# A change to a kernel

A Trainium2 kernel in Tile. Each change is traced through the code before it is run; then its result is given, and at the end why.

## The inputs

From the reference program:

~~~python
D_MODEL = 2048
BATCH = 1
SEQ = 256
DEPTH = 2
N_MEM = 256
EPS = 1e-6
SC_WIDTH = 1024
SC_KERNEL = 3
SSD_HEADS = 32
SSD_HEAD_DIM = 64
SSD_WIDTH = SSD_HEADS * SSD_HEAD_DIM
SSD_STATE = 128
SSD_GROUPS = 4
SSD_CONV = 4
SSD_CHUNK = 128
SSD_CONV_DIM = SSD_WIDTH + 2 * SSD_GROUPS * SSD_STATE
DT_MIN = 0.001
DT_MAX = 0.1
MLA_HEADS = 16
MLA_Q_RANK = 768
MLA_KV_RANK = 512
MLA_NOPE = 128
MLA_ROPE = 64
MLA_V = 128
MLA_WIDTH = MLA_HEADS * MLA_V
ROPE_THETA = 10000.0
Q_BLOCK = 128
MEM_HEADS = 4
MEM_HEAD_DIM = 128
MEM_WIDTH = MEM_HEADS * MEM_HEAD_DIM
EVEN_SPLITS = (SC_WIDTH, SC_WIDTH, SC_WIDTH, SC_WIDTH,
               SSD_WIDTH, SSD_CONV_DIM, SSD_HEADS, MEM_WIDTH, MEM_WIDTH)
EVEN_IN = sum(EVEN_SPLITS)
EVEN_OUT = SC_WIDTH + SSD_WIDTH + MEM_WIDTH
ODD_SPLITS = (MLA_Q_RANK, MLA_KV_RANK, MLA_ROPE, MLA_WIDTH, MEM_WIDTH, MEM_WIDTH)
ODD_IN = sum(ODD_SPLITS)
ODD_OUT = MLA_WIDTH + MEM_WIDTH
kernel_name = "hybrid_shortconv_ssd_mla_memory"
~~~

The reference program's inputs, by name, type and shape:

~~~text
x: float32 [1, 256, 2048]
mem: float32 [1, 256, 2048]
positions: int32 [1, 256]
mem_norm_w: float32 [2048]
norm0_w: float32 [2048]
w_in0: float32 [2048, 10272]
sc_conv_w: float32 [3, 1024]
ssd_conv_w: float32 [4, 3072]
ssd_conv_b: float32 [3072]
ssd_dt_bias: float32 [32]
ssd_a_log: float32 [32]
ssd_d: float32 [32]
ssd_norm_w: float32 [2048]
mem_k0: float32 [2048, 512]
mem_v0: float32 [2048, 512]
w_out0: float32 [3584, 2048]
norm1_w: float32 [2048]
w_in1: float32 [2048, 4416]
mla_q_norm_w: float32 [768]
mla_kv_norm_w: float32 [512]
mla_w_uq: float32 [768, 3072]
mla_w_ukv: float32 [512, 4096]
mem_k1: float32 [2048, 512]
mem_v1: float32 [2048, 512]
w_out1: float32 [2560, 2048]
final_norm_w: float32 [2048]
~~~

## The kernel

This version passes the check below. Parts that the changes do not touch are left out, as marked.

~~~python
from contextlib import ExitStack
import numpy as np
import concourse.bass as bass
import concourse.tile as tile
from concourse import mybir
from concourse.masks import make_identity
from concourse._compat import with_exitstack
F32 = mybir.dt.float32
F32R = mybir.dt.float32r
BF16 = mybir.dt.bfloat16
I32 = mybir.dt.int32
AF = mybir.ActivationFunctionType
ALU = mybir.AluOpType
AX = mybir.AxisListType
P = 128
T = 256
D = 2048
EPS = 1e-6
NEG = -1.0e30
MAGIC = 12582912.0
SPLIT_AHEAD = 2
RAMP = 1
LOAD_AHEAD = 2
SUB = 1024
RAW = 2048
N_SLOTS = 47
N_FIRST = 2
X_LOAD = 8
N_WARM = 17
O_LATE = 12
O_TURN = 8
CN_LAG = 2
CK_LAG = 3
PCB_LAG = 4
MQ_LAG = 2
MS_LAG = 3
MP_LAG = 2
KN_LAG = 2
SM_LAG = 3
PV_LAG = 3
DT_LAG = 3
XS_LAG = 4
XS_BUFS = 3
M_BUFS = 2
YP_LAG = 2
PG_LAG = 3
XD_BUFS = 2
HP_SPLIT = 1
HP_EV = 200
_COLS = {}
_NCOL = 0
# ... lines 52 to 55 left out
_SSD_B = 16
_SSD_C = 20
def _inv_2pi_pieces():
    from fractions import Fraction
    pi = Fraction(31415926535897932384626433832795028841971693993751, 10 ** 49)
    c = 1 / (2 * pi)
    out = []
    e = 14
    for _ in range(5):
        q = int(c * 2 ** e)
        out.append(float(Fraction(q, 2 ** e)))
        c -= Fraction(q, 2 ** e)
        e += 12
    return out
class _Stream:
    def __init__(self, nc, pool, raw_bufs, w_bufs):
        self.nc, self.pool, self.raw_bufs, self.w_bufs = nc, pool, raw_bufs, w_bufs
        self.units, self.subs, self.raws = [], [], []
        self.n_load = self.n_split = 0
    def add(self, src, step, kts, mm, post, name, sub=SUB, pack=False):
        n = src.shape[1]
        assert n == step * kts
        ui = len(self.units)
        first = len(self.subs)
        off = 0
        while off < n:
            ln = min(RAW, n - off)
            ri = len(self.raws)
            self.raws.append(dict(src=src[:, off:off + ln], n=ln, name=f"{name}r{off}"))
            so = 0
            while so < ln:
                sl = min(sub, ln - so)
                self.subs.append(dict(raw=ri, off=so, n=sl, k0=(off + so) // step, step=step, pack=pack,
                                      name=f"{name}_{off + so}"))
                so += sl
            off += ln
        self.units.append(dict(first=first, last=len(self.subs), kts=kts, mm=mm, post=post, name=name))
    def _load(self, upto):
        while self.n_load < min(upto, len(self.raws)):
            r = self.raws[self.n_load]
            if self.n_load < N_FIRST:
                r["t"] = []
            else:
                t = self.pool.tile([P, RAW], F32, name=f"raw_{r['name']}", tag="raw", bufs=self.raw_bufs)
                r["t"] = [t[:, c:c + 512] for c in range(0, r["n"], 512)]
                r["all"] = t
            if self.n_load < 8:
                step = 512 if self.n_load < N_FIRST else 1024
                for c in range(0, r["n"], step):
                    at = self.n_load * RAW + c
                    if at % 1024 == 0:
                        self.hook(at // 1024)
                    if self.n_load < N_FIRST:
                        r["t"].append(self.slot(f"raw_{r['name']}_{c}"))
                        to = r["t"][-1]
                    else:
                        to = t[:, c:c + step]
                    self.tc.keep_in_program_order(
                        (self.nc.scalar if at == 0 else self.nc.sync).dma_start(to, r["src"][:, c:c + step]))
                    if at == 0:
                        self.first()
            else:
                self.nc.sync.dma_start(t[:, :r["n"]], r["src"])
            self.n_load += 1
    def _split(self, upto):
        while self.n_split < min(upto, len(self.subs)):
            s = self.subs[self.n_split]
            self._load(s["raw"] + 1)
            n = s["n"]
            raw = self.raws[s["raw"]]
            if "all" in raw:
                src = raw["all"][:, s["off"]:s["off"] + n]
            h = self.pool.tile([P, SUB], F32R, name=f"wh_{s['name']}", tag="wh", bufs=self.w_bufs)
            if s["pack"]:
                hv = h[:, :2 * n].rearrange("p (k e c) -> p k e c", e=2, c=s["step"])
                sv = src.rearrange("p (k c) -> p k c", c=s["step"])
                self.nc.scalar.copy(hv[:, :, 0], sv)
                self.nc.vector.tensor_tensor(hv[:, :, 1], sv, hv.bitcast(F32)[:, :, 0], ALU.subtract)
                s["h"], s["l"], s["w"] = h, h, 2 * s["step"]
                self.n_split += 1
                continue
            s["w"] = s["step"]
            l = self.pool.tile([P, SUB], F32R, name=f"wl_{s['name']}", tag="wl", bufs=self.w_bufs)
            if self.n_split < 16:
                self.between(self.n_split)
            step = n if "all" in raw else 512
            for c in range(0, n, step):
                e = slice(c, c + step)
                part = src[:, e] if "all" in raw else raw["t"][(s["off"] + c) // 512]
                with self.tc.high_priority(HP_SPLIT):
                    i1 = self.nc.scalar.copy(h[:, e], part)
                    i2 = self.nc.vector.tensor_tensor(l[:, e], part, h.bitcast(F32)[:, e], ALU.subtract)
                if self.n_split < 16:
                    self.tc.keep_in_program_order(i1)
                    self.tc.keep_in_program_order(i2)
            s["h"], s["l"] = h, l
            self.n_split += 1
    def prefetch(self):
        self._load(LOAD_AHEAD)
    def run(self):
        live = []
        for u in self.units:
            acc, lows = None, []
            for si in range(u["first"], u["last"]):
                s = self.subs[si]
                self._split(si + 1 + min(SPLIT_AHEAD, max(si - RAMP, 0)))
                self._load(s["raw"] + 1 + LOAD_AHEAD + max(N_FIRST - s["raw"], 0))
                st = s["w"]
                part = [(k, k == 0, k == u["kts"] - 1, s["h"][:, kk * st:(kk + 1) * st], s["l"][:, kk * st:(kk + 1) * st])
                        for kk, k in enumerate(range(s["k0"], s["k0"] + s["n"] // s["step"]))]
                if hasattr(u["mm"], "many"):
                    acc = u["mm"].high(acc, part)
                    lows += part
                    if (si - u["first"]) % 2 == 0 and si + 1 < u["last"]:
                        continue
                    if len(lows) > len(part):
                        live = [g for g in live if next(g, self) is not self]
                    u["mm"].low(acc, lows)
                    lows = []
                else:
                    for one in part:
                        acc = u["mm"](acc, *one)
                live = [g for g in live if next(g, self) is not self]
            g = u["post"](acc)
            if g is not None and next(g, self) is not self:
                live.append(g)
        while live:
            live = [g for g in live if next(g, self) is not self]
@with_exitstack
def trunk_kernel(ctx, tc, a, out):
    nc = tc.nc
    V, A, G, PE = nc.vector, nc.scalar, nc.gpsimd, nc.tensor
    cst = ctx.enter_context(tc.tile_pool(name="cst", bufs=1))
    slot = ctx.enter_context(tc.tile_pool(name="slot", bufs=N_SLOTS))
    wp = ctx.enter_context(tc.tile_pool(name="wp", bufs=1))
    tp = ctx.enter_context(tc.tile_pool(name="tp", bufs=2))
    pmm = ctx.enter_context(tc.tile_pool(name="pmm", bufs=3, space=bass.MemoryType.PSUM))
    pat = ctx.enter_context(tc.tile_pool(name="pat", bufs=3, space=bass.MemoryType.PSUM))
    pyy = ctx.enter_context(tc.tile_pool(name="pyy", bufs=2, space=bass.MemoryType.PSUM))
    def S(name, dt=F32):
        return slot.tile([P, 512], dt, name=name, tag="s")
    def tmp(name, tag, bufs=2, shape=(P, T), dt=F32):
        return tp.tile(list(shape), dt, name=name, tag=tag, bufs=bufs)
    stream = _Stream(nc, wp, 3, 4)
    stream.tc = tc
    stream.slot = S
    ups = []
    for i in range(3):
        u_ = cst.tile([P, T + 4], F32, name=f"up{i}")
        G.memset(u_[:, 0:3], 0.0)
        ups.append(u_)
    def next_up():
        ups.append(ups.pop(0))
        return ups[-1]
    warm = cst.tile([P, 1], F32, name="warm")
    V.memset(warm, 0.0)
    wz = cst.tile([P, P], BF16, name="wz")
    V.memset(wz, 0.0)
    wps = pat.tile([P, 2, P], F32, name="warm_ps", tag="at")
    for _ in range(N_WARM):
        PE.matmul(wps, wz, wz.unsqueeze(1).to_broadcast([P, 2, P]), start=True, stop=True)
    cols = cst.tile([P, _NCOL], F32, name="cols")
    stream.first = lambda: tc.keep_in_program_order(A.activation(warm, warm, AF.Tanh))
    def col(name, i=0, n=P):
        if name in ("cv_w", "cv_b"):
            i += _COLS[name] - _COLS["cv_w"]
            return half[:, i:i + 1]
        return cols[:n, _COLS[name] + i:_COLS[name] + i + 1]
    c0 = _COLS["cv_w"]
    half = cst.tile([P, 120], F32, name="half")
    ident = cst.tile([P, P], F32, name="ident")
    make_identity(nc, ident)
    ones = cst.tile([P, P], F32, name="ones")
    G.memset(ones, 1.0)
    dbc = cst.tile([P, 32], F32, name="dbc")
    mask_qk = cst.tile([P, T], F32, name="mask_qk")
    G.memset(mask_qk, 0.0)
    G.affine_select(out=mask_qk[:, P:T], in_=mask_qk[:, P:T], compare_op=ALU.is_ge, fill=-NEG, base=0,
                    pattern=[[-1, P]], channel_multiplier=1)
    sel = cst.tile([64, 32], F32, name="sel")
    for i in range(2):
        G.tensor_copy(sel[i * 32:(i + 1) * 32], ident[i * 32:(i + 1) * 32, i * 32:(i + 1) * 32])
    tri = cst.tile([P, P], F32, name="tri")
    G.affine_select(out=tri, in_=ones, compare_op=ALU.is_ge, fill=0.0, base=0, pattern=[[1, P]], channel_multiplier=-1)
    ea = cst.tile([P, 64], F32, name="ea")
    dram = ctx.enter_context(tc.tile_pool(name="dram", bufs=1, space=bass.MemoryType.DRAM))
    acd = dram.tile([32, T], F32, name="acd")
    x1d = [dram.tile([P, 4 * T], F32, name=f"x1d{g}") for g in range(4)]
    def rsqrt(ssq, n, out):
# ... lines 245 to 253 left out
        for i in range(3):
            V.tensor_tensor(f, y, y, ALU.mult)
            V.scalar_tensor_tensor(f, f, -0.5, v, ALU.mult, ALU.mult)
            nxt = out if i == 2 else tmp("ny", "ny", 3, (P, 4))[:, :m]
            V.scalar_tensor_tensor(nxt, f, 1.5, y, ALU.add, ALU.mult)
            y = nxt
    def rcol(accs, n, name):
        pc = pat.tile([P, 2], F32, name=f"{name}_pc", tag="at")
        for i in range(2):
            for k, acc in enumerate(accs):
                PE.matmul(pc[:, i:i + 1], acc[:, i * P:(i + 1) * P], ones[:, 0:1], start=k == 0, stop=k == len(accs) - 1)
        r = tmp(f"{name}_r", "rcol", 3, (P, 2))
        rsqrt(pc, n, r)
        return r
    def rbcast(r, name, tag="rb", bufs=2):
        pb = pat.tile([P, T], F32, name=f"{name}_pb", tag="at")
        for i in range(2):
            dg = tmp("dg", "dg", 2, (P, P))
            V.tensor_scalar(dg, ident, r[:, i:i + 1], None, ALU.mult)
            PE.matmul(pb[:, i * P:(i + 1) * P], ones, dg, start=True, stop=True)
        rb = tmp(name, tag, bufs)
        A.copy(rb, pb)
        return rb
    def rfull(accs, n, name, tag="rb", bufs=2, spread=True, by=None):
        ps = pat.tile([P, T], F32, name=f"{name}_ss", tag="at")
        for k, acc in enumerate(accs):
            PE.matmul(ps, ones, acc, start=k == 0, stop=k == len(accs) - 1)
        out = tmp(name, tag, bufs)
        vf = S(f"{name}_vf")
        v, f = vf[:, 0:T], vf[:, T:2 * T]
        yi = S(f"{name}_yi", I32)[:, 0:T]
        if by is None:
            V.tensor_scalar(v, ps, 1.0 / n, EPS, ALU.mult, ALU.add)
        else:
            V.scalar_tensor_tensor(v, ps, 1.0 / n, by[1], ALU.mult, ALU.mult)
            V.tensor_scalar(v, v, EPS, None, ALU.add)
# ... lines 290 to 293 left out
        for i in range(3):
# ... lines 295 to 299 left out
            y = out
        if by is not None:
            V.tensor_tensor(out, out, by[0], ALU.mult)
        return out
    def hl(dst, src):
        A.copy(dst[:, 0:T], src)
        V.tensor_tensor(dst[:, T:2 * T], src, dst.bitcast(F32)[:, 0:T], ALU.subtract)
    def mm3(ps, lhs, rhs, start, stop):
        PE.matmul(ps, lhs[0], rhs[0], start=start, stop=False)
        PE.matmul(ps, lhs[0], rhs[1], start=False, stop=False)
        PE.matmul(ps, lhs[1], rhs[0], start=False, stop=stop)
    def split(src, h, l):
        A.copy(h, src)
        V.tensor_tensor(l, src, h.bitcast(F32), ALU.subtract)
        return h, l
    class mm_st:
        def __init__(self, x):
            self.x = x
        many = True
        def high(self, ps, part):
            if ps is None:
                ps = pmm.tile([P, 512], F32, name="ps_mm", tag="mm")
            for k, first, last, wh, wl in part:
                PE.matmul(ps, wh, self.x[k], start=first, stop=False)
            return ps
        def low(self, ps, part):
            for k, first, last, wh, wl in part:
                PE.matmul(ps[:, 0:T], wl, self.x[k][:, 0:T], start=False, stop=last)
    def mm_tm(x):
        def f(ps, k, first, last, wh, wl):
            if ps is None:
                ps = [pmm.tile([P, 512], F32, name=f"ps_tm{i}", tag="mm") for i in range(2)]
            for i in range(2):
                h, l = x[k][:, i * P:(i + 1) * P], x[k][:, T + i * P:T + (i + 1) * P]
                PE.matmul(ps[i], h, wh, start=first, stop=False)
                PE.matmul(ps[i], h, wl, start=False, stop=False)
                PE.matmul(ps[i], l, wh, start=False, stop=last)
            return ps
        return f
    def ev(ps, dst, m=P, scale=None):
        s1 = tmp("s1", "s1", 3)
        with tc.high_priority(HP_EV):
            if scale is None:
                A.copy(s1[:m], ps[:m, T:2 * T])
                V.tensor_tensor(dst, ps[:m, 0:T], s1[:m], ALU.add)
            else:
                A.mul(s1[:m], ps[:m, T:2 * T], scale)
                V.scalar_tensor_tensor(dst, ps[:m, 0:T], scale, s1[:m], ALU.mult, ALU.add)
    def silu(zh, name, dst=None):
        th = tmp(f"{name}_th", "th", 2)
        A.activation(th, zh, AF.Tanh)
        zs = tmp(name, "zs", 2) if dst is None else dst
        V.scalar_tensor_tensor(zs, th, 1.0, zh, ALU.add, ALU.mult)
        return zs
    memx = []
    x0 = []
    def mem_tile(k):
        return memx[(k + 1) // 2][:, (k + 1) % 2 * T:((k + 1) % 2 + 1) * T] if k else memx[0][:, 0:T]
    def load_mem(k):
        if k == 0 or k % 2 == 1:
            memx.append(S(f"memx{len(memx)}"))
        if k == 0:
            dst, src = memx[0][:, 0:T + 16], a["mem0"]
        elif k < 3 or k == 15:
            dst, src = mem_tile(k), a["memT"][:, (k - 1) * T:k * T]
        elif k % 2 == 1:
            dst, src = memx[-1], a["memT"][:, (k - 1) * T:(k + 1) * T]
        else:
            return
        tc.keep_in_program_order(nc.sync.dma_start(dst, src))
    stream.hook = load_mem
    stream.between = lambda k: memHL[k]
    def load_x():
        tc.keep_in_program_order(A.dma_start(cols, a["cols"]))
        G.tensor_scalar(half, cols[:, c0:c0 + 120], 0.5, None, ALU.mult)
        tc.keep_in_program_order(A.dma_start(dbc, a["ssd_d"].partition_broadcast(P)))
        for c in range(2):
            tc.keep_in_program_order(A.dma_start(ea[:, c * 32:(c + 1) * 32], a["a_log"].partition_broadcast(P)))
        for i in range(8):
            x0.append(S(f"x0_{i}"))
            nc.sync.dma_start(x0[i], a["xT"][:, 2 * i * T:(2 * i + 2) * T])
    class _Lazy:
        def __init__(self, make):
            self.t, self.make = [], make
        def __getitem__(self, k):
            while len(self.t) <= k:
                self.t.append(self.make(len(self.t)))
            return self.t[k]
    st = {}
# ... lines 389 to 413 left out
    def x_square():
        tc.keep_in_program_order(A.activation(ea, ea, AF.Exp))
        acc = S("xacc")
        for i in range(8):
            if i == 0:
                A.square(acc, x0[i])
            else:
                sq = S("sq2")
                A.square(sq, x0[i])
                V.tensor_tensor(acc, acc, sq, ALU.add)
        st["xacc"] = acc
    def x_norm():
        acc = st["xacc"]
        st["r0"] = yield from rfull([acc[:, 0:T], acc[:, T:2 * T]], D, "r0b")
    def x_split():
        r0 = st["r0"]
        for k in range(16):
            hn = tmp("hn", "hn", 2)
            V.scalar_tensor_tensor(hn, x0[k // 2][:, (k % 2) * T:(k % 2 + 1) * T], col("g0", k), r0, ALU.mult, ALU.mult)
            hh = S(f"h{k}", F32R)
            hl(hh, hn)
            hHL.append(hh)
            if k % 4 == 3:
                yield
    def rope_tables():
        rs_ = [S(f"rp{i}") for i in range(3)]
        R_ = lambda i: rs_[i // 2][:, (i % 2) * T:(i % 2 + 1) * T]
# ... lines 441 to 468 left out
        for _ in range(4):
            yield
        sn = cst.tile([P, T], F32, name="sinT")
        cs_ = cst.tile([P, T], F32, name="cosT")
# ... lines 473 to 480 left out
    def mem_norm():
        acc = st["macc"]
        rc = rcol([acc[:, 0:T], acc[:, T:2 * T]], D, "rmc")
        st["rmc"] = rc
        yield
        st["rm"] = rbcast(rc, "rm", "rm", 1)
    def put_k(l, j, ps):
        k = kT[l, j // 2][:, (j % 2) * T:(j % 2 + 1) * T]
        ev(ps, k)
        return k
# ... lines 491 to 494 left out
        ks = [put_k(0, j, ps) for j, ps in enumerate(pss[0])]
# ... lines 496 to 506 left out
    def post_k1(j):
        def f(ps):
            k = put_k(1, j, ps)
            V.tensor_tensor(k, k, st["rm"], ALU.mult)
        return f
    def post_v1(ps):
        for i in range(2):
            with tc.high_priority(HP_EV):
                A.mul(vm[1][i], ps[i], st["rmc"][:, i:i + 1])
    def mm_kv0(pss, k, first, last, wh, wl):
        if pss is None:
            pss = ([(pyy if i < 2 else pat).tile([P, 512], F32, name=f"ps_k0{i}", tag="py" if i < 2 else "at")
                    for i in range(4)], None)
        for i in range(4):
            PE.matmul(pss[0][i], wh[:, i * P:(i + 1) * P], memHL[k], start=first, stop=False)
        for i in range(4):
            PE.matmul(pss[0][i][:, 0:T], wl[:, i * P:(i + 1) * P], memHL[k][:, 0:T], start=False, stop=last)
        if k == X_LOAD:
            load_x()
        return pss[0], mm_tm(memHL)(pss[1], k, first, last, wh[:, 512:], wl[:, 512:])
    stream.add(a["wkv0"], 1024, 16, mm_kv0, post_kv0, "wkv0")
    for j in range(4):
        stream.add(a["wk1"][j], P, 16, mm_st(memHL), post_k1(j), f"wk1_{j}")
    stream.add(a["wv1"][0], 512, 16, mm_tm(memHL), post_v1, "wv1")
    yHL = {}
    def mm_pk(x, m):
        def f(ps, k, first, last, w, _):
            if ps is None:
                ps = pmm.tile([P, 512], F32, name="ps_pk", tag="mm")
            PE.matmul(ps[:2 * m], w, x[k], start=first, stop=last)
            return ps
        return f
    def post_dt(ps):
# ... lines 540 to 543 left out
        pv = pat.tile([P, 64], F32, name="pt_dt", tag="at")
        for c in range(2):
            PE.matmul(pv[:, c * 32:(c + 1) * 32], v[:, c * P:(c + 1) * P], sel, start=True, stop=True)
        W_ = lambda n: tmp(n, n, 1, (P, 64))
        v = W_("dt_v")
        A.copy(v, pv)
        na = W_("dt_n")
        V.scalar_tensor_tensor(na, v, -1.0, v, ALU.mult, ALU.min)
        u = W_("dt_u")
        A.activation(u, na, AF.Exp)
# ... lines 554 to 564 left out
        dtt = cst.tile([P, 128], F32, name="dtt")
# ... lines 566 to 568 left out
        for _ in range(DT_LAG):
            yield
        pa = pat.tile([P, 96], F32, name="pa_dt", tag="at")
        PE.matmul(pa[:, 0:64], tri, dA, start=True, stop=True)
        PE.matmul(pa[:, 64:96], ones, dA[:, 0:32], start=True, stop=True)
        ac = cst.tile([P, 64], F32, name="acum")
        A.copy(ac, pa[:, 0:64])
# ... lines 576 to 580 left out
        st["ac"], st["dtt"] = ac, dtt
        yield
        pt = pat.tile([32, T], F32, name="pt_ac", tag="at")
        for c in range(2):
            PE.transpose(pt[:, c * P:(c + 1) * P], ac[:, c * 32:(c + 1) * 32], ident)
        acT = tmp("acT", "dtv", 1, (32, T))
        A.copy(acT, pt)
        A.dma_start(acd, acT)
    def load_bc(j):
        t = tmp("acb", "acb", 3, (P, 2, 2, P))
        nc.sync.dma_start(t.rearrange("p h c q -> p (h c q)"),
                          acd[2 * j:2 * j + 2, :].rearrange("h t -> (h t)").unsqueeze(0).partition_broadcast(P))
        st["bc", j] = t
    def conv(up, j, taps, wname, dst, bias=None):
        if bias is None:
            V.tensor_scalar(dst, up[:, taps - 1:taps - 1 + T], col(wname, j * taps + taps - 1), None, ALU.mult)
        else:
            V.tensor_scalar(dst, up[:, taps - 1:taps - 1 + T], col(wname, j * taps + taps - 1), bias, ALU.mult, ALU.add)
        for t in range(taps - 2, -1, -1):
            V.scalar_tensor_tensor(dst, up[:, t:t + T], col(wname, j * taps + t), dst, ALU.mult, ALU.add)
    def conv_silu(ps, j, dst):
        up = next_up()
        ev(ps, up[:, 3:3 + T])
        c = tmp("cv", "ta", 2)
        conv(up, j, 4, "cv_w", c, col("cv_b", j))
        th = tmp("cth", "th", 2)
        A.activation(th, c, AF.Tanh)
        V.scalar_tensor_tensor(dst, th, 1.0, c, ALU.add, ALU.mult)
    Bt, Ct, cbT = {}, {}, {}
    def post_B(g):
        def f(ps):
            if g % 2 == 0:
                Bt[g] = S(f"Bt{g}")
                Bt[g + 1] = Bt[g][:, T:2 * T]
                Bt[g] = Bt[g][:, 0:T]
            conv_silu(ps, _SSD_B + g, Bt[g])
        return f
    def post_C(g):
        def f(ps):
            if g % 2 == 0:
                Ct[g] = S(f"Ct{g}")
                Ct[g + 1] = Ct[g][:, T:2 * T]
                Ct[g] = Ct[g][:, 0:T]
            cbT[g] = S(f"cbT{g}")[:, 0:384]
            if g >= 2:
                load_bc(g - 2)
            conv_silu(ps, _SSD_C + g, Ct[g])
            for _ in range(PCB_LAG):
                yield
            pc = pat.tile([P, 3, P], F32, name="pcb", tag="at")
            PE.matmul(pc[:, 0:2].rearrange("p c q -> p (c q)"), Bt[g][:, 0:P], Ct[g], start=True, stop=True)
            PE.matmul(pc[:, 2], Bt[g][:, P:T], Ct[g][:, P:T], start=True, stop=True)
            cb = cbT[g].rearrange("p (c q) -> p c q", c=3)
            A.copy(cb[:, 1], pc[:, 1])
            for c in (0, 2):
                V.tensor_tensor(cb[:, c], pc[:, c], tri, ALU.mult)
        return f
    def post_xs(j):
        def f(ps):
            g, jj = j // 4, j % 4
            if jj == 0:
                st["py"] = [pyy.tile([P, 512], F32, name=f"py{g}_{c}", tag="py") for c in range(2)]
                st["xsd"] = [S(f"xsd{g}_{c}") for c in range(2)]
                st["xe"] = S(f"xe{g}")
            py, xsd, xe = st["py"], st["xsd"], st["xe"]
            xs = tmp("xs", "xs", XS_BUFS)
            conv_silu(ps, j, xs)
            dtt = st["dtt"]
            bcq = st["bc", j]
            for hh in range(2):
                h = 2 * j + hh
                for c in range(2):
                    A.activation(bcq[:, hh, c], bcq[:, hh, c], AF.Relu, bias=st["ac"][:, c * 32 + h:c * 32 + h + 1],
                                 scale=-1.0)
            m = tmp("m", "m", M_BUFS, (P, 2, T))
            A.activation(m.rearrange("p h t -> p (h t)"), bcq.rearrange("p h c q -> p (h c q)"), AF.Exp, scale=-1.0)
            m4 = m.rearrange("p h (c q) -> p h c q", c=2)
            cb = cbT[g].rearrange("p (c q) -> p c q", c=3)[:, 0:3:2, :]
            G.tensor_tensor(m4, m4, cb.unsqueeze(1).to_broadcast([P, 2, 2, P]), ALU.mult)
            if j + 2 < 16:
                load_bc(j + 2)
            for _ in range(XS_LAG):
                yield
            pt = pat.tile([P, 2, 2, 64], F32, name="ptx", tag="at")
            for c in range(2):
                PE.transpose(pt[:, c].rearrange("p h d -> p (h d)"), xs[:, c * P:(c + 1) * P], ident)
            xd = tmp("xd", "xd", XD_BUFS, (P, 2, 2, 64))
            bc = lambda ap: ap.unsqueeze(2).to_broadcast([P, 2, 64])
            for c in range(2):
                V.tensor_tensor(xd[:, c], pt[:, c], bc(dtt[:, c * 32 + 2 * j:c * 32 + 2 * j + 2]), ALU.mult)
                V.tensor_tensor(xsd[c][:, jj * P:(jj + 1) * P].rearrange("p (h d) -> p h d", h=2), pt[:, c],
                                bc(dbc[:, 2 * j:2 * j + 2]), ALU.mult)
            V.tensor_tensor(xe[:, jj * P:(jj + 1) * P].rearrange("p (h d) -> p h d", h=2), pt[:, 0],
                            bc(dtt[:, 64 + 2 * j:64 + 2 * j + 2]), ALU.mult)
            for _ in range(YP_LAG):
                yield
            for hh in range(2):
                o = slice(jj * P + hh * 64, jj * P + hh * 64 + 64)
                for c in range(2):
                    PE.matmul(py[c][:, o], m[:, hh, c * P:(c + 1) * P], xd[:, c, hh, :], start=True, stop=True)
            if jj == 3:
                yo = pat.tile([P, 8, 64], F32, name="pyo", tag="at")
                PE.matmul(yo.rearrange("p h d -> p (h d)"), cbT[g][:, P:2 * P], xe, start=True, stop=True)
                yo_ = S(f"yo{g}")
                V.tensor_tensor(yo_.rearrange("p (h d) -> p h d", h=8), yo,
                                dtt[:, 96 + 8 * g:104 + 8 * g].unsqueeze(2).to_broadcast([P, 8, 64]), ALU.mult)
                G.tensor_tensor(xsd[1], xsd[1], yo_, ALU.add)
        return f
    def post_z(g):
        def f(ps):
            py, xsd = st["py"], st["xsd"]
            zs = []
            for c in range(2):
                th = S("zth")
                A.activation(th, ps[c], AF.Tanh, scale=0.5)
                V.scalar_tensor_tensor(th, th, 1.0, ps[c], ALU.add, ALU.mult)
                zs.append(th)
            yield
            yield
            ssq_ = tmp("gss", "gss", 2, (P, 2))
            hp = tc.high_priority(HP_EV)
            hp.__enter__()
            for c in range(2):
                V.tensor_tensor(xsd[c], py[c], xsd[c], ALU.add)
                V.scalar_tensor_tensor(xsd[c], xsd[c], 0.5, zs[c], ALU.mult, ALU.mult)
                A.activation(zs[c], xsd[c], AF.Square, accum_out=ssq_[:, c:c + 1])
            rg = tmp("grg", "grg", 2, (P, 2))
            rsqrt(ssq_, 512, rg)
            for c in range(2):
                V.tensor_scalar(xsd[c], xsd[c], rg[:, c:c + 1], None, ALU.mult)
            hp.__exit__(None, None, None)
            for _ in range(PG_LAG):
                yield
            for i in range(2):
                pt = pat.tile([P, 2, T], F32, name="ptg", tag="at")
                for e in range(2):
                    for c in range(2):
                        PE.transpose(pt[:, e, c * P:(c + 1) * P], xsd[c][:, (2 * i + e) * P:(2 * i + e + 1) * P], ident)
                for e in range(2):
                    jj = 4 * g + 2 * i + e
                    t = S(f"yb{jj}", F32R)
                    yHL[jj] = t
                    A.activation(t[:, 0:T], pt[:, e], AF.Copy, scale=col("ssd_g", jj))
                    V.scalar_tensor_tensor(t[:, T:2 * T], pt[:, e], col("ssd_g", jj), t.bitcast(F32)[:, 0:T],
                                           ALU.mult, ALU.subtract)
        return f
    def attn_mem(l, j, q, key):
        ks = tmp("memkHL", "acb", 3, (P, 512), F32R)
        kh = split(kT[l, j // 2][:, (j % 2) * T:(j % 2 + 1) * T], ks[:, 0:T], ks[:, T:2 * T])
        qs = tmp("memqHL", "acb", 3, (P, 512), F32R)
        qh = split(q, qs[:, 0:T], qs[:, T:2 * T])
        for _ in range(MQ_LAG):
            yield
        ps = pat.tile([P, 2, T], F32, name="ps_s", tag="at")
        for i in range(2):
            b = slice(i * P, (i + 1) * P)
            mm3(ps[:, i], (qh[0][:, b], qh[1][:, b]), kh, True, True)
        nm = tmp("nm", "nm", 2, (P, 2))
        hp = tc.high_priority(HP_EV)
        hp.__enter__()
        V.tensor_reduce(nm, ps, AX.X, ALU.max, negate=True)
        p = S("p").rearrange("p (i t) -> p i t", t=T)
        sm = tmp("sm", "sm", 2, (P, 2))
        for i in range(2):
            A.activation(p[:, i], ps[:, i], AF.Exp, bias=nm[:, i:i + 1], accum_out=sm[:, i:i + 1])
        V.reciprocal(sm, sm)
        for i in range(2):
            V.tensor_scalar(p[:, i], p[:, i], sm[:, i:i + 1], None, ALU.mult)
        hp.__exit__(None, None, None)
        for _ in range(MS_LAG):
            yield
        pt = pat.tile([P, 2, T], F32, name="ps_pt", tag="at")
        for i in range(2):
            for b in range(2):
                PE.transpose(pt[:, b, i * P:(i + 1) * P], p[:, i, b * P:(b + 1) * P], ident)
        vs = tmp("memvHL", "m", M_BUFS, (P, 2, 2, P), F32R)
        vh = [split(vm[l][b][:, j * P:(j + 1) * P], vs[:, 0, b], vs[:, 1, b]) for b in range(2)]
        pT = [S(f"pT{e}", F32R) for e in range(2)]
        ph = split(pt.rearrange("p b q -> p (b q)"), *pT)
        for _ in range(MP_LAG):
            yield
        po = pyy.tile([P, T], F32, name="po", tag="py")
        for b in range(2):
            c = slice(b * T, (b + 1) * T)
            mm3(po, vh[b], (ph[0][:, c], ph[1][:, c]), b == 0, b == 1)
        y = tmp("ym", "hn", 2)
        V.tensor_tensor(y, po, st["zm", key], ALU.mult)
        yHL[key] = S(f"y{key}", F32R)
        hl(yHL[key], y)
    MS = 128 ** -0.5
    def post_mq0(j):
        def f(ps):
            q = tmp("q", "q", 3)
            ev(ps, q, scale=MS)
            yield
            yield from attn_mem(0, j, q, 16 + j)
        return f
    def post_mz0(j):
        def f(ps):
            zh = tmp("zh", "zh", 2)
            ev(ps, zh, scale=0.5)
            st["zm", 16 + j] = silu(zh, "zs")
        return f
    def post_scv(j):
        def f(ps):
            v = tmp("scv", "xs", XS_BUFS)
            ev(ps, v)
            st["scv"] = v
            if j == 0:
                yield from rope_tables()
        return f
    def post_scc(ps):
        c = tmp("scc", "ta", 2)
        ev(ps, c)
        up = next_up()
        V.tensor_tensor(up[:, 3:3 + T], c, st["scv"], ALU.mult)
        st["up"] = up[:, 1:]
    def post_scb(j):
        def f(ps):
            b = tmp("scb", "ta", 2)
            ev(ps, b)
            cv = tmp("sccv", "yd", 2)
            conv(st["up"], j, 3, "sc_w", cv)
            V.tensor_tensor(cv, cv, b, ALU.mult)
            st["scy"] = cv
        return f
    def post_scz(j):
        def f(ps):
            zh = tmp("zh", "zh", 2)
            ev(ps, zh, scale=0.5)
            zs = silu(zh, "zs")
            t = tmp("sct", "hn", 2)
            V.tensor_tensor(t, st["scy"], zs, ALU.mult)
            yHL[20 + j] = S(f"ya{j}", F32R)
            hl(yHL[20 + j], t)
        return f
# ... lines 817 to 835 left out
    h1 = []
    def post_x1(j):
        def f(ps):
            if j % 4 == 0:
                st["xr"] = [S(f"xr{j}_{i}") for i in range(2)]
                for i in range(2):
                    nc.sync.dma_start(st["xr"][i], a["xT"][:, (j + 2 * i) * T:(j + 2 * i + 2) * T])
            x = st["xr"][(j % 4) // 2][:, (j % 2) * T:(j % 2 + 1) * T]
            with tc.high_priority(HP_EV):
                V.tensor_tensor(x, ps[:, 0:T], x, ALU.add)
                V.tensor_tensor(x, ps[:, T:2 * T], x, ALU.add)
            hh = S(f"h1_{j}", F32R)
            A.activation(hh[:, 0:T], x, AF.Copy, scale=col("g1", j))
            V.scalar_tensor_tensor(hh[:, T:2 * T], x, col("g1", j), hh.bitcast(F32)[:, 0:T], ALU.mult, ALU.subtract)
            h1.append(hh)
            if j % 2 == 1:
                A.dma_start(x1d[j // 4][:, (j % 4 - 1) * T:(j % 4 + 1) * T], st["xr"][(j % 4) // 2])
            if j == 0:
                st["xacc"] = tmp("x1acc", "gacc", 2)
                A.square(st["xacc"], x)
            else:
                sq = tmp("sq", "sq", 2)
                A.square(sq, x)
                G.tensor_tensor(st["xacc"], st["xacc"], sq, ALU.add)
            if j == 15:
                yield
                st["r1"] = yield from rfull([st["xacc"]], D, "r1", "rm", 1, False)
        return f
    class _Y:
        def __getitem__(self, k):
            return yHL[k]
    for j in range(16):
        stream.add(a["w_out0"][j], P, 28, mm_st(_Y()), post_x1(j), f"wo0_{j}")
    def evr(ps, dst, m=P, scale=None):
        t = tmp("evr", "ta", 2)
        ev(ps, t[:m], m, scale)
        G.tensor_tensor(dst, t[:m], st["r1"][:m], ALU.mult)
    cHL = {"q": [], "kv": []}
    def post_c(which, j, n, gname):
        def f(ps):
            if j % 2 == 0:
                st["cr", which, j // 2] = S(f"cr{which}{j}")
            c = st["cr", which, j // 2][:, (j % 2) * T:(j % 2 + 1) * T]
            ev(ps, c)
            if j == 0:
                st["cacc"] = tmp("cacc", "gacc", 2)
                A.square(st["cacc"], c)
            else:
                sq = tmp("sq", "sq", 2)
                A.square(sq, c)
                G.tensor_tensor(st["cacc"], st["cacc"], sq, ALU.add)
            if j == n - 1:
                acc = st["cacc"]
                for _ in range(CN_LAG if n == 6 else CK_LAG):
                    yield
                if which == "q":
                    st["r1sq"] = S("r1sq")[:, 0:T]
                    V.tensor_tensor(st["r1sq"], st["r1"], st["r1"], ALU.mult)
                r = yield from rfull([acc], n * P, "rc", by=(st["r1"], st["r1sq"]))
                for i in range(n):
                    t = tmp("ct", "hn", 2)
                    V.scalar_tensor_tensor(t, st["cr", which, i // 2][:, (i % 2) * T:(i % 2 + 1) * T], col(gname, i), r,
                                           ALU.mult, ALU.mult)
                    hh = S(f"c{which}HL{i}", F32R)
                    hl(hh, t)
                    cHL[which].append(hh)
        return f
    def rope(src, dst):
        t = tmp("rop", "yd", 2)
        for i in range(4):
            A.copy(t[i * 32:(i + 1) * 32], src[(i ^ 1) * 32:(i ^ 1) * 32 + 32])
        V.tensor_tensor(t, t, st["sin"], ALU.mult)
        u = tmp("rop2", "gacc", 2)
        G.tensor_tensor(u, src, st["cos"], ALU.mult)
        G.tensor_tensor(dst, t, u, ALU.add)
    def post_kr(ps):
# ... lines 912 to 922 left out
        krp = cst.tile([P, 2, P], F32, name="krpad")
# ... lines 924 to 926 left out
        st["krp"] = krp
    def post_mq1(j):
        def f(ps):
            q = tmp("q", "q", 3)
            evr(ps, q, scale=MS)
            yield
            yield from attn_mem(1, j, q, 100 + j)
        return f
    def post_mz1(j):
        def f(ps):
            zh = tmp("zh", "zh", 2)
            evr(ps, zh, scale=0.5)
            st["zm", 100 + j] = silu(zh, "zs")
        return f
    w1 = a["w_in1"]
    for j in range(6):
        stream.add(w1[j], P, 16, mm_st(h1), post_c("q", j, 6, "gq"), f"cq{j}")
    for j in range(4):
        stream.add(w1[6 + j], P, 16, mm_st(h1), post_c("kv", j, 4, "gkv"), f"ckv{j}")
    stream.add(a["w_kr"], 64, 16, mm_pk(h1, 64), post_kr, "kr", sub=512, pack=True)
    AS = 192 ** -0.5
    def post_uqn(h):
        def f(ps):
            if h % 2 == 0:
                st["qnp"] = S(f"qn{h}")
            q = st["qnp"][:, (h % 2) * T:(h % 2 + 1) * T]
            ev(ps, q, scale=-AS)
            st["qn", h] = q
            qs = tmp("qnHL", "xs", XS_BUFS, (P, T), F32R)
            st["qnHL", h] = split(q[:, P:T], qs[:, 0:P], qs[:, P:T])
        return f
    def post_uqr(i):
        def f(ps):
            q = tmp("uqr", "zh", 2)
            ev(ps, q, scale=-AS)
            qr = tmp("uqrr", "q", 3)
            rope(q, qr)
            st["qr", i] = qr
            qs = tmp("qrHL", "sq", 2, (P, 2, P), F32R)
            for e in range(2):
                r, o = slice(64 * e, 64 * e + 64), slice(64 - 64 * e, P - 64 * e)
                A.copy(qs[r, e], qr[r, P:T])
                V.tensor_tensor(qs[o, e], qr[r, P:T], qs.bitcast(F32)[r, e], ALU.subtract)
            st["qrHL", i] = qs
        return f
    def post_uk(h, then):
        def f(ps):
            if h % 2 == 0:
                st["knp"] = S(f"kn{h}")
            k = st["knp"][:, (h % 2) * T:(h % 2 + 1) * T]
            ev(ps, k)
            ks = tmp("knHL", "acb", 3, (P, 512), F32R)
            st["kn", h], st["knHL", h] = k, split(k, ks[:, 0:T], ks[:, T:2 * T])
            for _ in range(KN_LAG + (h == 0)):
                yield
            yield from then(h)
        return f
    def post_uv(g):
        def f(ps):
            v1 = S(f"v{g}")
            A.copy(v1, ps[1])
            st["v", g] = split(ps[0], S(f"v{g}_h", F32R), S(f"v{g}_l", F32R)) + (v1,)
        return f
    def mla(h):
        zs = st["zc", h]
        q, k, qr = st["qn", h], st["kn", h], st["qr", h // 2]
        qs, (krh, krl) = st["qrHL", h // 2][:, h % 2], st["krHL"]
        ps = pat.tile([P, 384], F32, name="ps_l", tag="at")
        PE.matmul(ps[:, 0:P], q[:, 0:P], k[:, 0:P], start=True, stop=False)
        PE.matmul(ps[:, 0:P], qr[:, 0:P], st["krp"][:, h % 2], start=False, stop=True)
        mm3(ps[:, P:384], st["qnHL", h], st["knHL", h], True, False)
        PE.matmul(ps[:, P:384], qs, krh, start=False, stop=False)
        PE.matmul(ps[:, P:384], qs, krl, start=False, stop=True)
        nm = tmp("nm", "nm", 2, (P, 2))
        p = S("pl")
        sm = tmp("sm", "sm", 2, (P, 2))
        hp = tc.high_priority(HP_EV)
        hp.__enter__()
        for i, (b, m) in enumerate(((slice(0, P), mask_qk[:, P:T]), (slice(P, 384), mask_qk))):
            V.tensor_tensor_reduce(p[:, b], ps[:, b], m, 1.0, -NEG, ALU.add, ALU.min, nm[:, i:i + 1])
            A.activation(p[:, b], p[:, b], AF.Exp, bias=nm[:, i:i + 1], scale=-1.0, accum_out=sm[:, i:i + 1])
        V.reciprocal(sm, sm)
        V.tensor_scalar(p[:, 0:P], p[:, 0:P], sm[:, 0:1], None, ALU.mult)
        V.tensor_scalar(p[:, P:384], p[:, P:384], sm[:, 1:2], None, ALU.mult)
        hp.__exit__(None, None, None)
        for _ in range(SM_LAG):
            yield
        pt = pat.tile([P, 384], F32, name="ps_lt", tag="at")
        for i in range(3):
            PE.transpose(pt[:, i * P:(i + 1) * P], p[:, i * P:(i + 1) * P], ident)
        pT = tmp("plT", "m", M_BUFS, (P, 512), F32R)
        p1 = tmp("plT1", "plT1", 2, (P, P))
        ph = split(pt[:, 0:T], pT[:, 0:T], pT[:, T:2 * T])
        A.copy(p1, pt[:, T:384])
        for _ in range(PV_LAG):
            yield
        po = pyy.tile([P, T], F32, name="pol", tag="py")
        vh, vl, v1 = st["v", h // 4]
        hs = slice((h % 4) * P, (h % 4 + 1) * P)
        mm3(po, (vh[:, hs], vl[:, hs]), ph, True, False)
        PE.matmul(po[:, P:T], v1[:, hs], p1, start=False, stop=True)
        y = tmp("yl", "hn", 2)
        V.tensor_tensor(y, po, zs, ALU.mult)
        yHL[200 + h] = S(f"yl{h}", F32R)
        hl(yHL[200 + h], y)
    def post_zc(h):
        def f(ps):
            zh = tmp("zh", "zh", 2)
            evr(ps, zh, scale=0.5)
            if h % 2 == 0:
                st["zcp"] = S(f"zc{h}")
            st["zc", h] = silu(zh, "zs", dst=st["zcp"][:, (h % 2) * T:(h % 2 + 1) * T])
        return f
    for h in range(16):
        stream.add(w1[10 + h], P, 16, mm_st(h1), post_zc(h), f"zc{h}")
        if h % 3 == 1 and h < 12:
            j = h // 3
            stream.add(w1[26 + j], P, 16, mm_st(h1), post_mq1(j), f"mq1_{j}")
            stream.add(w1[30 + j], P, 16, mm_st(h1), post_mz1(j), f"mz1_{j}")
    for i in range(8):
        if i % 2 == 0:
            stream.add(a["w_uv"][i // 2], 512, 4, mm_tm(cHL["kv"]), post_uv(i // 2), f"uv{i}")
        stream.add(a["w_uqr"][i], P, 6, mm_st(cHL["q"]), post_uqr(i), f"uqr{i}")
        for h in (2 * i, 2 * i + 1):
            stream.add(a["w_uqn"][h], P, 6, mm_st(cHL["q"]), post_uqn(h), f"uqn{h}")
            stream.add(a["w_uk"][h], P, 4, mm_st(cHL["kv"]), post_uk(h, mla), f"uk{h}")
    x1t = [[None] * 4 for _ in range(2)]
    ssq = cst.tile([P, 2, 5], F32, name="ssq")
    class _Y1:
        def __getitem__(self, k):
            return yHL[100 + k] if k < 4 else yHL[200 + k - 4]
    def prep_o(g):
        gfin = [S(f"gf{g}_{i}") for i in range(2)]
        for i in range(2):
            nc.sync.dma_start(gfin[i], a["gf"][:, g * 512:(g + 1) * 512].partition_broadcast(P))
        xg = [S(f"xg{g}_{i}") for i in range(2)]
        for i in range(2):
            nc.sync.dma_start(xg[i], x1d[g][:, 2 * i * T:(2 * i + 2) * T])
        st["o", g] = (gfin, xg)
    def turn_o(g):
        gfin, xg = st["o", g]
        xts = []
        for i in range(2):
            pt = pat.tile([P, 512], F32, name="pt_x", tag="at")
            for c in range(4):
                PE.transpose(pt[:, c * P:(c + 1) * P], xg[c // 2][:, (c % 2) * T + i * P:(c % 2) * T + (i + 1) * P], ident)
            xt = S(f"x1t{g}_{i}")
            A.copy(xt, pt)
            xts.append(xt)
        st["o", g] = (gfin, xts)
    def mm_o(g):
        y1 = _Y1()
        late = O_LATE if g == 3 else 20
        held = []
        def one(ps, i, k, first, last, wh, wl, parts=None):
            h, l = y1[k][:, i * P:(i + 1) * P], y1[k][:, T + i * P:T + (i + 1) * P]
            for c0, p in (parts or ps[i]):
                n = slice(c0, c0 + p.shape[1])
                PE.matmul(p, h, wh[:, n], start=first, stop=False)
                PE.matmul(p, h, wl[:, n], start=False, stop=False)
                PE.matmul(p, l, wh[:, n], start=False, stop=last)
        def f(ps, k, first, last, wh, wl):
            if ps is None:
                if g < 3:
                    ps = [[(0, pmm.tile([P, 512], F32, name=f"ps_o{i}", tag="mm"))] for i in range(2)]
                else:
                    ps = [[(0, pmm.tile([P, 512], F32, name="ps_o0", tag="mm"))],
                          [(0, pmm.tile([P, 256], F32, name="ps_o1", tag="mm")),
                           (256, pyy.tile([P, 256], F32, name="ps_o2", tag="py"))]]
            if k == 2:
                prep_o(g)
            if k == O_TURN:
                turn_o(g)
            one(ps, 0, k, first, last, wh, wl)
            if k < late:
                one(ps, 1, k, first, last, wh, wl)
            else:
                held.append((k, first, last, wh, wl))
                if last:
                    for part in ps[1]:
                        for e in held:
                            one(ps, 1, *e, parts=[part])
            return ps
        return f
    def post_o(g):
        def f(ps):
            gfin, xts = st["o", g]
            for i in range(2):
                xt = xts[i]
                if g == 3:
                    pre = tmp("rp", "rp", 2, (P, 1))
                    V.tensor_reduce(pre, ssq[:, i, 0:3], AX.X, ALU.add)
                    V.tensor_scalar(pre, pre, 1.0 / D, EPS, ALU.mult, ALU.add)
                for pi, (c0, p) in enumerate(ps[i]):
                    n = slice(c0, c0 + p.shape[1])
                    V.tensor_tensor(xt[:, n], p, xt[:, n], ALU.add)
                    jk = S("jk")
                    A.activation(jk[:, n], xt[:, n], AF.Square, accum_out=ssq[:, i, g + pi:g + pi + 1])
                    if pi + 1 < len(ps[i]):
                        V.scalar_tensor_tensor(pre, ssq[:, i, 3:4], 1.0 / D, pre, ALU.mult, ALU.add)
                    V.tensor_tensor(gfin[i][:, n], xt[:, n], gfin[i][:, n], ALU.mult)
                x1t[i][g] = gfin[i]
                if g == 2 and i == 1:
                    A.activation(warm, ssq[:, 1, 2:3], AF.Sqrt)
                if g == 3:
                    s_ = ssq[:, i, 2 + len(ps[i]):3 + len(ps[i])]
                    v, y, z = (tmp(n, n, 2, (P, 1)) for n in ("rv", "ry", "rz"))
                    A.activation(y, s_, AF.Sqrt, scale=1.0 / D, bias=pre)
                    V.scalar_tensor_tensor(v, s_, 1.0 / D, pre, ALU.mult, ALU.add)
                    V.reciprocal(y, y)
                    V.tensor_tensor(z, y, y, ALU.mult)
                    V.scalar_tensor_tensor(z, z, -0.5, v, ALU.mult, ALU.mult)
                    V.scalar_tensor_tensor(y, z, 1.5, y, ALU.add, ALU.mult)
                    for gg in (3, 0, 1, 2):
                        xo = x1t[i][gg]
                        if gg == 0:
                            A.mul(xo, xo, y)
                        else:
                            V.tensor_scalar(xo, xo, y, None, ALU.mult)
                        (A if gg == 0 else nc.sync).dma_start(out[i * P:(i + 1) * P, gg * 512:(gg + 1) * 512], xo)
# ... lines 1147 to 1150 left out
def _pack_st(w):
    k, c = w.shape
    return np.ascontiguousarray(w.reshape(k // P, P, c // P, P).transpose(2, 1, 0, 3).reshape(c // P, P, k))
def _pack_tm(w):
    k, c = w.shape
    return np.ascontiguousarray(w.reshape(k // P, P, c // 512, 512).transpose(2, 1, 0, 3).reshape(c // 512, P, (k // P) * 512))
def _pack_x(x):
    t, d = x.shape
    return np.ascontiguousarray(x.T.reshape(d // P, P, t).transpose(1, 0, 2).reshape(P, (d // P) * t))
def _vec(v):
    return v.reshape(-1, P).T
def _inv_freq():
    return (10000.0 ** (-np.arange(32) / 32)).astype(np.float32)
def _layout(i):
# ... lines 1165 to 1167 left out
    w1 = f("w_in1")
# ... lines 1169 to 1173 left out
    def conv_cols(w):
        taps, c = w.shape
        return w.reshape(taps, c // P, P).transpose(2, 1, 0).reshape(P, (c // P) * taps)
    def pad(v):
        r = np.zeros((P, 1), np.float32)
        r[:v.shape[0], 0] = v
        return r
    cols = np.concatenate([
# ... lines 1182 to 1184 left out
        np.tile(_inv_freq(), 4)[:, None], np.tile(np.repeat(np.array([-1.0, 1.0], np.float32), 32), 2)[:, None]],
# ... lines 1186 to 1211 left out
def kernel(**inputs):
# ... lines 1213 to 1216 left out
    for name, v in _layout(inputs).items():
        arrays[f"in_{name}_dram"] = v
        args[name] = nc.dram_tensor(f"in_{name}_dram", v.shape, mybir.dt.from_np(v.dtype), kind="ExternalInput").ap()
    out = nc.dram_tensor("out_0_dram", (T, D), F32, kind="ExternalOutput").ap()
# ... lines 1221 to 1225 left out
~~~

## The check

Each version is built for the chip and then run in the instruction-level simulator with its race detector on. The run must end, and the outputs must be finite and agree with the reference within bounds. A version can fail by a data race, a semaphore race, a deadlock, NaN or inf, wrong values, a read of memory that it has not written, or a refusal by the build. The simulator fills memory that was never written with NaN and refuses most reads of bytes that still belong to an earlier tile. Tile gives a tile its slot at its first write; tiles of one tag take their slots in the order in which the code first writes them, while other ready work may be reordered; a deadlock over slots is found when the kernel is built. The race detector takes semaphore waits and drains, with what follows from them, as order. Queue order serves between TensorE's matmuls and transposes, except in the row-tile case below; on another engine it does not order a compute instruction's write after an earlier compute instruction's read, whatever the distance. It also counts as data races, when nothing orders them, two engines on one PSUM bank and 32-partition quadrant, reads included; two matmuls from different row tiles of one tiling mode into one bank and quadrant; and two Pool instructions in which different Q7 cores both read or both write the same 16 partitions, the cores being counted from each operand's start partition. A wait on an engine's compute instruction covers its earlier compute instructions. Most reads of SBUF or PSUM bytes last written under another tensor's name are refused, padding included.

## Change 1, to the kernel above

~~~diff
--- before.py
+++ after.py
@@ -23,7 +23,7 @@
 LOAD_AHEAD = 2
 SUB = 1024
 RAW = 2048
-N_SLOTS = 47
+N_SLOTS = 46
 N_FIRST = 2
 X_LOAD = 8
 N_WARM = 17
@@ -587,7 +587,7 @@
         A.copy(acT, pt)
         A.dma_start(acd, acT)
     def load_bc(j):
-        t = tmp("acb", "acb", 3, (P, 2, 2, P))
+        t = tmp("acb", "acb", 4, (P, 2, 2, P))
         nc.sync.dma_start(t.rearrange("p h c q -> p (h c q)"),
                           acd[2 * j:2 * j + 2, :].rearrange("h t -> (h t)").unsqueeze(0).partition_broadcast(P))
         st["bc", j] = t
@@ -725,9 +725,9 @@
                                            ALU.mult, ALU.subtract)
         return f
     def attn_mem(l, j, q, key):
-        ks = tmp("memkHL", "acb", 3, (P, 512), F32R)
+        ks = tmp("memkHL", "acb", 4, (P, 512), F32R)
         kh = split(kT[l, j // 2][:, (j % 2) * T:(j % 2 + 1) * T], ks[:, 0:T], ks[:, T:2 * T])
-        qs = tmp("memqHL", "acb", 3, (P, 512), F32R)
+        qs = tmp("memqHL", "acb", 4, (P, 512), F32R)
         qh = split(q, qs[:, 0:T], qs[:, T:2 * T])
         for _ in range(MQ_LAG):
             yield
@@ -975,9 +975,9 @@
                 st["knp"] = S(f"kn{h}")
             k = st["knp"][:, (h % 2) * T:(h % 2 + 1) * T]
             ev(ps, k)
-            ks = tmp("knHL", "acb", 3, (P, 512), F32R)
+            ks = tmp("knHL", "acb", 4, (P, 512), F32R)
             st["kn", h], st["knHL", h] = k, split(k, ks[:, 0:T], ks[:, T:2 * T])
-            for _ in range(KN_LAG + (h == 0)):
+            for _ in range(KN_LAG):
                 yield
             yield from then(h)
         return f
@@ -988,7 +988,6 @@
             st["v", g] = split(ps[0], S(f"v{g}_h", F32R), S(f"v{g}_l", F32R)) + (v1,)
         return f
     def mla(h):
-        zs = st["zc", h]
         q, k, qr = st["qn", h], st["kn", h], st["qr", h // 2]
         qs, (krh, krl) = st["qrHL", h // 2][:, h % 2], st["krHL"]
         ps = pat.tile([P, 384], F32, name="ps_l", tag="at")
@@ -1026,7 +1025,7 @@
         mm3(po, (vh[:, hs], vl[:, hs]), ph, True, False)
         PE.matmul(po[:, P:T], v1[:, hs], p1, start=False, stop=True)
         y = tmp("yl", "hn", 2)
-        V.tensor_tensor(y, po, zs, ALU.mult)
+        V.tensor_tensor(y, po, st["zc", h], ALU.mult)
         yHL[200 + h] = S(f"yl{h}", F32R)
         hl(yHL[200 + h], y)
     def post_zc(h):
@@ -1037,12 +1036,16 @@
                 st["zcp"] = S(f"zc{h}")
             st["zc", h] = silu(zh, "zs", dst=st["zcp"][:, (h % 2) * T:(h % 2 + 1) * T])
         return f
-    for h in range(16):
+    def add_zc(h):
         stream.add(w1[10 + h], P, 16, mm_st(h1), post_zc(h), f"zc{h}")
-        if h % 3 == 1 and h < 12:
-            j = h // 3
-            stream.add(w1[26 + j], P, 16, mm_st(h1), post_mq1(j), f"mq1_{j}")
-            stream.add(w1[30 + j], P, 16, mm_st(h1), post_mz1(j), f"mz1_{j}")
+    def add_mem(j):
+        stream.add(w1[26 + j], P, 16, mm_st(h1), post_mq1(j), f"mq1_{j}")
+        stream.add(w1[30 + j], P, 16, mm_st(h1), post_mz1(j), f"mz1_{j}")
+    fill = [(add_zc, 0), (add_zc, 1), (add_mem, 0), (add_zc, 2)]
+    for j in range(16):
+        fill.append((add_mem, 1 + j // 4) if j in (2, 6, 10) else (add_zc, j + 3 - min((j + 1) // 4, 3)))
+    for f, i in fill[:4]:
+        f(i)
     for i in range(8):
         if i % 2 == 0:
             stream.add(a["w_uv"][i // 2], 512, 4, mm_tm(cHL["kv"]), post_uv(i // 2), f"uv{i}")
@@ -1050,6 +1053,8 @@
         for h in (2 * i, 2 * i + 1):
             stream.add(a["w_uqn"][h], P, 6, mm_st(cHL["q"]), post_uqn(h), f"uqn{h}")
             stream.add(a["w_uk"][h], P, 4, mm_st(cHL["kv"]), post_uk(h, mla), f"uk{h}")
+            f, n = fill[4 + h]
+            f(n)
     x1t = [[None] * 4 for _ in range(2)]
     ssq = cst.tile([P, 2, 5], F32, name="ssq")
     class _Y1:
~~~

### Trace

1. Hunks in diff order.
 - `N_SLOTS = 46`: pool `slot`, tag "s", loses one 2 KiB slot.
 - `load_bc`, `attn_mem` (two tiles) and `post_uk`: tag "acb" goes from 3 to 4 buffers of 2 KiB.
 - `post_uk`: head 0 loses its extra yield.
 - `mla`: `st["zc", h]` is looked up at the last multiply, not at the start.
 - Unit order: the `zc`, `mq1` and `mz1` units, which read `h1`, are spread through the MLA heads by `fill`.

2. Space: minus 512 fp32 in "s", plus 512 fp32 in "acb". Net zero bytes per partition. Every "acb" user now says 4, so the tag is consistent.

3. Does `fill` name every unit once? The prefix is zc0, zc1, mem0, zc2. Then j=0 gives zc3, j=1 zc4, j=2 mem1, j=3 zc(6-1)=5, j=6 mem2, j=7 zc(10-2)=8, j=10 mem3, j=11 zc(14-3)=11, j=15 zc15. All 16 zc and 4 mem units appear, 20 entries. Closed.

4. Is `st["zc", h]` set before the late lookup? A zc unit has 2048 columns, so two subs. `high` on the first sub continues; the second gives one live step before `low` and one after. That makes 2 live steps. uqn, uk and uqr have one sub and 1 step; uv has 2.
 After the first `next` in uk(h), `mla` starts at live step L2, the transposes come at L5, and the final multiply at L8 (lags 2, 3, 3). zc12 to zc15 are posted after L2 of their own head, before L8; lower heads are earlier still. Closed by `for _ in range(PV_LAG)`.

5. Is `cHL["kv"]` filled before uv0 indexes it? The ckv3 generator has 2 steps from kr and 10 from the five prefix units, 12 in all. Three go to `CK_LAG`. The yields inside `rfull` are partly left out, so this place is not decided on its own.

6. Which "s" slots now live longer? Each `h1_{j}` is an `S` tile, 16 of them, and every zc unit multiplies by all of `h1`. The last reader was ahead of uv0; now it is zc15, after uk15. So 16 slots stay held across the whole MLA section, while `yHL[200 + h] = S(...)` adds one slot per head, held until the output projection. Question: does the tag still fit in 46?

7. Code order around head 11, by live steps.
 - mem3 follows uk10. Head 10 reaches L8 in the second step of zc11, so yl10 is allocated there.
 - attn_mem(1,3) is first called after mq1_3; mz1_3 gives 2 steps, uqn11 and uk11 one each, zc11 two, and the second step of uv12 writes `y103`.
 - `post_uv(3)` then takes v3, v3_h and v3_l.
 - uqr6 is head 11's L5; uqn12 is L6 and its post takes qn12; uk12 is L7 and its post takes kn12.
 - zc12 step one is head 11's L8: the first write of yl11. Step two is head 12's L2, which takes pl12.
 First writes in tag "s" therefore run v3 (three), qn12, kn12, yl11, pl12.

8. Count what is held when yl11 wants its slot, after giving back everything that can be given back. v2 and the zc10 pair can be released: head 11's PV matmuls and its multiply into the "hn" tile need no new "s" tile. pl11 is released by its transposes, and qn10/kn10 by head 11's logits.
 Still held:
 - h1: 16.
 - `cqHL` 6 and `ckvHL` 4: 10.
 - y100 to y103: 4.
 - yl0 to yl10: 11.
 - v3, v3_h, v3_l: 3.
 - qn12 and kn12: 2.
 Sum 16+10+4+11+3+2 = 46, all of `N_SLOTS`. yl11 is the 47th, without counting any slot the left-out code may hold.

9. Can one of the 46 be freed without yl11?
 - h1 waits for the zc15 matmuls. "mm" has three slots taken in order, and the units before zc15 include uqn14 and uk14, whose `ev` writes qn14 and kn14, "s" tiles later than yl11. Blocked.
 - The c tiles wait for uqn15 and uk15, behind the same evacuations.
 - The y and yl tiles wait for the `mm_o` matmuls, which need every head's y.
 - v3 waits for heads 12 to 15, whose probabilities live in `p = S("pl")`; pl12 is after yl11.
 - qn12 and kn12 serve heads 12 and 13. Head 13's logits tile is tag "at". `ps_lt` of head 12 is first written at head 12's L5, in zc13's first step; head 13's `ps_l` comes in zc13's second step. The head 12 transposes read pl12, which cannot be allocated, so head 13's `ps_l` may not be first written and qn12/kn12 stay.
 Every release depends on yl11 or on a later "s" tile. The cycle is closed.

10. Was this present earlier? With h1 dead before uv0, the same point held 46-16 = 30, plus the zc pairs for heads 12 to 15 (2), well under 47. The extension of h1's life is what fills the tag; the dropped slot tightens it by one. Even with one more slot, pl12 would be next to ask, with the same 46 plus yl11 held.

11. Remaining places. Four "acb" buffers only loosen that tag. Removing head 0's extra yield starts its logits at L2; `qn`, `qr` and `kn` are posted by then. `krHL` is set in partly left-out `post_kr`, not decided here. No new instruction or operand type appears.

12. Weighing: the slot cycle does not depend on the schedule, since first writes in a tag keep code order and no reordering frees any of the 46. It is met while the build assigns slots, before a run could show a race or a value. Forecast: a deadlock over tag "s" at yl11 or earlier.

Verdict before the run: it deadlocks (chance of passing: 4 in 100).

### Result

The version deadlocked.

~~~text
DeadlockException: Deadlock detected!
Tile yl7_9977 (needed by I-9978, InstTensorCopy from kernel.py::305) is waiting for a slot of tag 's' of pool 'slot' (bufs=46); all of that tag's slots are held by ckvHL0_8072, ckvHL1_8077, ckvHL2_8082, ckvHL3_8087, cqHL0_7803, cqHL1_7808, cqHL2_7813, cqHL3_7818, cqHL4_7823, cqHL5_7828, h1_0_6040, h1_10_6902, h1_11_6987, h1_12_7077, h1_13_7162, h1_14_7248, h1_15_7333, h1_1_6124, h1_2_6210, h1_3_6295, h1_4_6385, h1_5_6470, h1_6_6556, h1_7_6641, h1_8_6731, h1_9_6816, kT1_1_135, kn8_9936, krHL_7947, qn8_9914, v2_9842, v2_h_9844, v2_l_9845, vm1_0_138, vm1_1_139, y100_8398, y101_9077, y102_9839, yl [cut]
Tile raw_uk12r0_10609 (needed by I-10610, InstDMACopy from kernel.py::118) is waiting for a slot of tag 'raw' of pool 'wp' (bufs=3); all of that tag's slots are held by raw_uqn12r0_10559, raw_uqr6r0_10465, raw_uv6r0_10444.
Tile ps_mm_10446 (needed by I-10447, InstMatmult from kernel.py::323) is waiting for a slot of tag 'mm' of pool 'pmm' (bufs=3); all of that tag's slots are held by ps_mm_10193, ps_mm_10229, ps_mm_10396.
Tile wh_uv6_1024_10476 (needed by I-10478, InstTensorCopy from kernel.py::146) is waiting for a slot of tag 'wh' of pool 'wp' (bufs=4); all of that tag's slots are held by wh_uk11_0_10336, wh_uv6_0_10461, wh_zc11_0_10392, wh_zc11_1024_10440.
If the tiles on a line above must be live at the same time, raise bufs= for their tag or give some of them another tag.
  line 1226, in kernel: with tile.TileContext(nc) as tc:
~~~

## Trying a fix

Steps 6 and 9 found this cycle. It closes already at `yl7`: besides the 16 `h1` tiles, the cut list shows `krHL`, `kT1_1`, `vm1_0` and `vm1_1`, which step 8 did not count. `fill[4 + h]` set it off; `h1` must die earlier, so four fills follow each early head.

~~~diff
--- before.py
+++ after.py
@@ -1054,6 +1054,6 @@
             stream.add(a["w_uqn"][h], P, 6, mm_st(cHL["q"]), post_uqn(h), f"uqn{h}")
             stream.add(a["w_uk"][h], P, 4, mm_st(cHL["kv"]), post_uk(h, mla), f"uk{h}")
-            f, n = fill[4 + h]
-            f(n)
+            for f, n in fill[4 + 4 * h:8 + 4 * h]:
+                f(n)
     x1t = [[None] * 4 for _ in range(2)]
     ssq = cst.tile([P, 2, 5], F32, name="ssq")
~~~

All 16 fills run after heads 0 to 3, so `h1` ends with zc15, just before yl3 is written. Recounted in code order, tag "s" peaks at exactly 46: at the zc10 pair (16+10+1+3+3+2+5+3+2+1) and again at the `p` of mem3. That leaves no spare slot, so one miscount deadlocks. "acb", "zs" and "m" stay within their buffers by the same count. A race hidden by the deadlock remains possible; passing is likelier than not. Chance of passing: 73 in 100.

The patched version passed the check.

The run confirms that all units, with 16 fills after heads 0 to 3, fit in the 46 slots of tag "s", with no deadlock and no race or wrong value. It does not prove the counted peak, and the patched version was not run on a chip. The count covers the section of the moved units, and it rests on left-out lines, where `krHL`, `kT` and `vm` are made. The try's "one miscount deadlocks" goes too far: a higher count in code order blocks only where no holder can be freed without the waiting write, since other ready work may be reordered. The patch cures the fault. It keeps the other parts of the change and gives up fill units behind heads 4 to 15.

## Why change 1 failed

By the check, first writes in a tag keep code order; by the message, a tile waits while others hold all of its tag's slots. The tag therefore has to hold every tile already written whose last reader has not yet run. Before the change, every zc, mq1 and mz1 unit stood ahead of uv0, so the `h1` tiles were dead before the heads' `yl` tiles piled up. After it, `h1` lasts to zc15, and `kT1_1`, `vm1_0` and `vm1_1` last to mem3; the units ahead of both write "s" tiles that come later than `yl7`.

On a chip. The build stops while the instructions are being ordered, so no program exists and nothing reaches a chip.

The trace in hindsight. Steps 6 and 9 decided it.

Step 4's "lower heads are earlier still" is false for head 11. By `fill`, zc11 follows uk11 and is posted after head 11's own L2, as zc12 to zc15 are for theirs.

Step 7's "second step of uv12" should be uv6, since the loop names `uv{i}` with i=6.

Step 8's "Sum 16+10+4+11+3+2 = 46" adds up but leaves out krHL, so head 11 would need 47 before yl11. krHL is made in left-out code, which the step allowed for; the counts in step 10 leave it out as well. The build stops four heads sooner, which step 12's "or earlier" covers.

Step 5's doubt on `cHL["kv"]`: all four ckvHL tiles were allocated.

To carry over. When units that read tiles of a tag are moved later in a Tile kernel, recount that tag at each later first write, with tiles kept for the moved units themselves, and ask whether any holder can be freed without that write.
